# A change to a kernel

A Trainium2 kernel in Tile. Each change is traced through the code before it is run; then its result is given, and at the end why.

## The reference

~~~python
import math
import jax
import jax.numpy as jnp
from jax import lax
import numpy as np
D_MODEL = 1024
BATCH = 1
SEQ = 1024
DEPTH = 1
DEC_BATCH = 1
DEC_SEQ = 256
PAST_LEN = 128
D_CONV = D_MODEL
CONV_WIDTH = 3
D_MLSTM = D_MODEL
N_MLSTM_HEADS = 4
HEAD_DIM = D_MLSTM // N_MLSTM_HEADS
CHUNK = 128
N_GATE_SLOTS = 4
D_IN = 4 * D_CONV + 5 * D_MLSTM + N_GATE_SLOTS * N_MLSTM_HEADS + 2 * D_MODEL
EPS = 1e-6
NEG_BIG = -1e30
kernel_name = "hybrid_conv_mlstm_bidir_encoder"
def rms_norm(x, g):
    xf = x.astype(jnp.float32)
    y = xf * lax.rsqrt(jnp.mean(xf * xf, axis=-1, keepdims=True) + EPS)
    return (y * g.astype(jnp.float32)).astype(x.dtype)
def split_combined(p):
    sizes = [D_CONV, D_CONV, D_CONV, D_CONV,
             D_MLSTM, D_MLSTM, D_MLSTM, D_MLSTM, D_MLSTM,
             N_GATE_SLOTS * N_MLSTM_HEADS,
             2 * D_MODEL]
    idx = []
    acc = 0
    for s in sizes[:-1]:
        acc += s
        idx.append(acc)
    return jnp.split(p, idx, axis=-1)
def centred_dwconv3(u, w, b):
    up = jnp.pad(u, ((0, 0), (1, 1), (0, 0)))
    return up[:, :-2] * w[0] + up[:, 1:-1] * w[1] + up[:, 2:] * w[2] + b
def mlstm_chunkwise(q, k, v, i_pre, f_pre):
    bsz, seq, nh, d = q.shape
    nc = seq // CHUNK
    def chunks4(a):
        return a.reshape(bsz, nc, CHUNK, nh, d).transpose(1, 0, 3, 2, 4)
    def chunks3(a):
        return a.reshape(bsz, nc, CHUNK, nh).transpose(1, 0, 3, 2)
    logf = jax.nn.log_sigmoid(f_pre)
    mask = jnp.tril(jnp.ones((CHUNK, CHUNK), dtype=bool))
    def body(carry, inp):
        C, n, m = carry
        qc, kc, vc, ic, lfc = inp
        b = jnp.cumsum(lfc, axis=-1)
        Dlog = b[..., :, None] - b[..., None, :] + ic[..., None, :]
        Dlog = jnp.where(mask, Dlog, NEG_BIG)
        inter = b + m[..., None]
        m_t = jnp.maximum(jnp.max(Dlog, axis=-1), inter)
        Dexp = jnp.exp(Dlog - m_t[..., None])
        inter_w = jnp.exp(inter - m_t)
        S = jnp.einsum('bhtd,bhsd->bhts', qc, kc) * Dexp
        num = jnp.einsum('bhts,bhsd->bhtd', S, vc) + inter_w[..., None] * jnp.einsum('bhtd,bhde->bhte', qc, C)
        den_raw = jnp.sum(S, axis=-1) + inter_w * jnp.einsum('bhtd,bhd->bht', qc, n)
        den = jnp.maximum(jnp.abs(den_raw), jnp.exp(-m_t))
        h = num / den[..., None]
        bL = b[..., -1]
        a = bL[..., None] - b + ic
        m_new = jnp.maximum(bL + m, jnp.max(a, axis=-1))
        w = jnp.exp(a - m_new[..., None])
        decay = jnp.exp(bL + m - m_new)
        C_new = decay[..., None, None] * C + jnp.einsum('bhs,bhsd,bhse->bhde', w, kc, vc)
        n_new = decay[..., None] * n + jnp.einsum('bhs,bhsd->bhd', w, kc)
        return (C_new, n_new, m_new), h
    init = (jnp.zeros((bsz, nh, d, d), jnp.float32),
            jnp.zeros((bsz, nh, d), jnp.float32),
            jnp.zeros((bsz, nh), jnp.float32))
    _, hs = lax.scan(body, init, (chunks4(q), chunks4(k), chunks4(v), chunks3(i_pre), chunks3(logf)))
    return hs.transpose(1, 0, 3, 2, 4).reshape(bsz, seq, nh, d)
def mixer_layer(x, c, w_ada, b_ada, norm_g, w_in, b_gates, conv_w, conv_b, mh_norm_g,
                w_proj_conv, w_proj_mlstm, w_out):
    bsz, seq, _ = x.shape
    mod = c @ w_ada + b_ada
    shift, scale, gate = jnp.split(mod[:, None, :], 3, axis=-1)
    h = rms_norm(x, norm_g) * (1.0 + scale) + shift
    p = h @ w_in
    cb, cc, cx, cz, q, k, v, o, mz, gpre, gmerge = split_combined(p)
    y_conv = cb * centred_dwconv3(cc * cx, conv_w, conv_b) * jax.nn.silu(cz)
    qf = q.astype(jnp.float32).reshape(bsz, seq, N_MLSTM_HEADS, HEAD_DIM)
    kf = k.astype(jnp.float32).reshape(bsz, seq, N_MLSTM_HEADS, HEAD_DIM) * (HEAD_DIM ** -0.5)
    vf = v.astype(jnp.float32).reshape(bsz, seq, N_MLSTM_HEADS, HEAD_DIM)
    g = gpre.astype(jnp.float32).reshape(bsz, seq, N_GATE_SLOTS, N_MLSTM_HEADS) + b_gates.astype(jnp.float32)
    h_fwd = mlstm_chunkwise(qf, kf, vf, g[:, :, 0], g[:, :, 1])
    h_bwd = jnp.flip(mlstm_chunkwise(jnp.flip(qf, 1), jnp.flip(kf, 1), jnp.flip(vf, 1),
                                     jnp.flip(g[:, :, 2], 1), jnp.flip(g[:, :, 3], 1)), 1)
    hm = h_fwd + h_bwd
    hm = hm * lax.rsqrt(jnp.mean(hm * hm, axis=-1, keepdims=True) + EPS)
    hm = hm * mh_norm_g.astype(jnp.float32).reshape(N_MLSTM_HEADS, HEAD_DIM)
    hm = hm.reshape(bsz, seq, D_MLSTM).astype(x.dtype)
    y_m = jax.nn.sigmoid(o) * hm * jax.nn.silu(mz)
    g_conv, g_mlstm = jnp.split(jax.nn.sigmoid(gmerge), 2, axis=-1)
    merged = g_conv * (y_conv @ w_proj_conv) + g_mlstm * (y_m @ w_proj_mlstm)
    return x + gate * (merged @ w_out)
def setup_inputs(seed: int = 0) -> dict:
    key = jax.random.key(seed)
    ks = jax.random.split(key, 20)
    f32 = jnp.float32
    D = D_MODEL
    nrm = lambda k, shape, s: jax.random.normal(k, shape, f32) * s
    forget_base = 3.0 + jnp.linspace(0.0, 3.0, N_MLSTM_HEADS, dtype=f32)
    b_gates = jnp.stack([
        nrm(ks[0], (DEPTH, N_MLSTM_HEADS), 0.1),
        forget_base + nrm(ks[1], (DEPTH, N_MLSTM_HEADS), 0.1),
        nrm(ks[2], (DEPTH, N_MLSTM_HEADS), 0.1),
        forget_base + nrm(ks[3], (DEPTH, N_MLSTM_HEADS), 0.1),
    ], axis=1)
    return {
        "x_prompt": nrm(ks[4], (BATCH, SEQ, D), 1.0),
        "x_sample": nrm(ks[5], (DEC_BATCH, DEC_SEQ, D), 1.0),
        "c_prompt": nrm(ks[6], (BATCH, D), 1.0),
        "c_sample": nrm(ks[7], (DEC_BATCH, D), 1.0),
        "w_ada": nrm(ks[8], (DEPTH, D, 3 * D), 0.1 * D ** -0.5),
        "b_ada": nrm(ks[9], (DEPTH, 3 * D), 0.02),
        "norm_g": 1.0 + nrm(ks[10], (DEPTH, D), 0.02),
        "w_in": nrm(ks[11], (DEPTH, D, D_IN), D ** -0.5),
        "b_gates": b_gates,
        "conv_w": nrm(ks[12], (DEPTH, CONV_WIDTH, D_CONV), CONV_WIDTH ** -0.5),
        "conv_b": nrm(ks[13], (DEPTH, D_CONV), 0.02),
        "mh_norm_g": 1.0 + nrm(ks[14], (DEPTH, D_MLSTM), 0.02),
        "w_proj_conv": nrm(ks[15], (DEPTH, D_CONV, D), D_CONV ** -0.5),
        "w_proj_mlstm": nrm(ks[16], (DEPTH, D_MLSTM, D), D_MLSTM ** -0.5),
        "w_out": nrm(ks[17], (DEPTH, D, D), D ** -0.5),
        "final_norm_g": 1.0 + nrm(ks[18], (D,), 0.02),
    }
def reference(x_prompt, x_sample, c_prompt, c_sample, w_ada, b_ada, norm_g, w_in, b_gates,
              conv_w, conv_b, mh_norm_g, w_proj_conv, w_proj_mlstm, w_out, final_norm_g):
    def trunk(x, c):
        for l in range(DEPTH):
            x = mixer_layer(x, c, w_ada[l], b_ada[l], norm_g[l], w_in[l], b_gates[l], conv_w[l],
                            conv_b[l], mh_norm_g[l], w_proj_conv[l], w_proj_mlstm[l], w_out[l])
        return rms_norm(x, final_norm_g)
    y_prompt = trunk(x_prompt, c_prompt)
    y_sample = trunk(x_sample, c_sample)
    return (y_prompt, y_sample)
_drawn_inputs = setup_inputs
def setup_inputs(seed=0):
    import zlib
    import numpy as np
    out = dict(_drawn_inputs(seed))
    spreads = {}
    factors = {'b_ada': 6.929,
     'norm_g': 8.0,
     'b_gates': 4.101,
     'conv_b': 172.109,
     'mh_norm_g': 200.0,
     'w_proj_mlstm': 3.117,
     'final_norm_g': 22.149}
    for name, (base, spread) in spreads.items():
        noise = np.random.default_rng([zlib.crc32(name.encode()), seed]).standard_normal(out[name].shape)
        drawn = base * np.exp(spread * noise) if base else spread * noise
        out[name] = jnp.asarray(drawn.astype(out[name].dtype))
    for name, factor in factors.items():
        out[name] = (out[name] * factor).astype(out[name].dtype)
    return out
~~~

## The kernel

This version passes the check below. Parts that the changes do not touch are left out, as marked.

~~~python
from contextlib import ExitStack
from itertools import chain
import concourse.bass as bass
import concourse.tile as tile
from concourse import mybir
from concourse.masks import make_identity
from concourse._compat import with_exitstack
F32 = mybir.dt.float32
F32R = mybir.dt.float32r
AF = mybir.ActivationFunctionType
ALU = mybir.AluOpType
DRAM = bass.MemoryType.DRAM
PSUM = bass.MemoryType.PSUM
P = 128
D = 1024
KT = D // P
# ... lines 17 to 20 left out
NC = T // P
EPS = 1e-6
# ... lines 23 to 31 left out
def fp(ap):
    return ap.bitcast(F32)
class Board:
# ... lines 35 to 37 left out
        def __init__(self, pool, shape, dt, tag, bufs, t=None):
# ... lines 39 to 49 left out
        self.writer, self.readers, self.places = {}, {}, {}
    def buf(self, pool, shape, dt, tag, bufs, t=None):
        b = self.Buf(pool, shape, dt, tag, bufs, t)
        self.places.setdefault((id(pool), tag), []).append(b)
        return b
    def op(self, eng, us, f, r=(), w=(), after=(), low=False, slack=0.0):
        o = self.Op()
        o.eng, o.us, o.f, o.low, o.step, o.n, o.played, o.slack = eng, us, f, low, self.step, len(self.ops), False, slack
        o.before = set(after)
        for t in r:
            if t in self.writer:
                o.before.add(self.writer[t])
        for t in w:
            o.before.update(self.readers.get(t, ()))
            if t in self.writer:
                o.before.add(self.writer[t])
        for t in w:
            self.writer[t], self.readers[t] = o, []
        for t in r:
            if t not in w:
                self.readers.setdefault(t, []).append(o)
        o.before.discard(o)
        o.bufs = list(dict.fromkeys(b for t in (*r, *w) for b in (t if isinstance(t, tuple) else (t,)) if isinstance(b, self.Buf)))
        for b in o.bufs:
            b.users.append(o)
        self.ops.append(o)
        return o
    def order(self):
        free = dict.fromkeys(("PE", "DVE", "ACT", "POOL", "SP"), 0.0)
        lanes = free["SP"] = self.FIRST
        after, count = {}, {}
# ... lines 81 to 85 left out
        spare, turn, left = {}, {}, {}
# ... lines 87 to 93 left out
        at, res = {}, []
# ... lines 95 to 161 left out
):
    nc = tc.nc
    V, A, G, PE = nc.vector, nc.scalar, nc.gpsimd, nc.tensor
    dma = nc.sync.dma_start
# ... lines 166 to 173 left out
    wo = w_out[0].rearrange("(k p) n -> p k n", p=P)
    const = ctx.enter_context(tc.tile_pool(name="const", bufs=1))
    dram = ctx.enter_context(tc.tile_pool(name="dram", bufs=1, space=DRAM))
    pstack = ctx.enter_context(ExitStack())
    psA = pstack.enter_context(tc.tile_pool(name="psA", bufs=2, space=PSUM))
    a_dr = dram.tile([P, P], F32, name="a_dr")
    zc_dr = dram.tile([D, T], F32, name="zc_dr")
    gb_dr = dram.tile([2, D], F32, name="gb_dr")
    yc_dr = [dram.tile([D, T], F32, name="yc_dr" + part) for part in "HL"]
    kn_dr = dram.tile([T, D], F32, name="kn_dr")
    ex_dr = dram.tile([NH * NC // 2, P, 4 * P], F32, name="ex_dr")
    ym_dr = dram.tile([D, T], F32, name="ym_dr")
    og_dr = dram.tile([D, T], F32, name="og_dr")
    th_dr = dram.tile([2 * D, T], F32, name="th_dr")
    qT_dr = dram.tile([D, T], F32, name="qT_dr")
# ... lines 189 to 195 stand in the diff
    G.memset(masks[:], 0.0)
    G.affine_select(out=masks[:, 0, :], in_=masks[:, 0, :], pattern=[[-1, P]], compare_op=ALU.is_ge,
                    fill=NEG, base=0, channel_multiplier=1)
    G.affine_select(out=masks[:, 1, :], in_=masks[:, 1, :], pattern=[[1, P]], compare_op=ALU.is_ge,
                    fill=NEG, base=0, channel_multiplier=-1)
# ... lines 201 to 205 left out
    A.dma_start(rows[0:8, :], c_prompt.rearrange("a (r p) -> (a r) p", p=P))
    A.dma_start(rows[8:16, :], c_sample.rearrange("a (r p) -> (a r) p", p=P))
# ... lines 208 to 218 left out
    def load_pair(pool, src, ca, cb, bufs):
        raws = []
        for j in range(2):
            raw = pool.tile([P, 4, 2 * P], F32, tag="raw", bufs=bufs, name="raw")
# ... lines 223 to 229 left out
    def split_w(pool, src, eng, shape=(P, 4, P)):
        wh = pool.tile(list(shape), F32R, tag="wh", name="wh")
        wl = pool.tile(list(shape), F32R, tag="wl", name="wl")
# ... lines 233 to 235 left out
    s1 = const.tile([P, KT, 2], F32, name="s1")
    shf = const.tile([P, KT, 2], F32, name="shf")
    board = Board()
    op, buf = board.op, board.buf
    hand = ctx.enter_context(ExitStack())
    hand.enter_context(tc.manual_schedule(engines={e.engine for e in (V, A, G, PE, nc.sync)}))
    wp = ctx.enter_context(tc.tile_pool(name="wp", bufs=4))
# ... lines 243 to 255 left out
    def load(kb, dst, src, r, w, low=False):
        op("SP", kb, lambda: dma(dst(), src), r=r, w=w, low=low)
    def store(kb, dst, src, r, w=()):
# ... lines 259 to 261 left out
    def split_op(src, r, shape=(P, 4, P)):
        wh, wl = (buf(wp, list(shape), F32R, nm, 4) for nm in ("wh", "wl"))
        op("ACT", .63, lambda: A.copy(wh[:], src()), r=r, w=[wh])
        op("POOL", 1.4, lambda: G.tensor_tensor(out=wl[:], in0=src(), in1=fp(wh[:]), op=ALU.subtract), r=[*r, wh], w=[wl])
# ... lines 266 to 295 left out
    rst, ssq = (const.tile([P, NC], F32, name=nm) for nm in ("rst", "ssq"))
    GROUPS = [range(0, 3), range(3, 5), range(5, 8), range(8, 10)]
    def both_parts(nm, src, ks=range(4)):
# ... lines 299 to 303 left out
            op("DVE", .83, lambda hi=hi, lo=lo, x=x: V.tensor_tensor(out=lo(), in0=x[:], in1=fp(hi()), op=ALU.subtract),
               r=[(x, 0), (x, 1), bh], w=[bl])
    def combine(out, a, b, o=ALU.subtract):
        for i in range(4):
            op("DVE", .83, lambda i=i: V.tensor_tensor(out=out[i][:], in0=a[i][:], in1=b[i][:], op=o),
               r=[(a[i], 0), (a[i], 1), (b[i], 0), (b[i], 1)], w=[(out[i], 0), (out[i], 1)])
# ... lines 310 to 328 left out
                    op("DVE", 1.3, lambda c=c, x=x, out=out: V.tensor_tensor_reduce(
                        out=out(), in0=x(), in1=x(), op0=ALU.mult,
                        op1=ALU.add, scale=1.0, scalar=0.0, accum_out=ssq[:, c:c + 1]), r=[tok], w=[jt, ("ssq", c)])
# ... lines 332 to 335 left out
            op("DVE", .2, lambda: V.tensor_scalar(out=ssq[:, s], in0=ssq[:, s], scalar1=1.0 / D, scalar2=EPS, op0=ALU.mult,
                                                  op1=ALU.add), r=sq, w=sq)
# ... lines 338 to 348 left out
                op("DVE", .75, lambda c=c, x=x: V.tensor_scalar(out=x(), in0=x(), scalar1=rst[:, c:c + 1], scalar2=None,
                                                                op0=ALU.mult), r=[tok, ("rst", cs[0])], w=[tok])
# ... lines 351 to 365 left out
                    op("DVE", .39 + .1 * len(cs), lambda px=px, dst=dst, d0=d0, sc=sc, sh=sh: V.tensor_scalar(
                        out=dst[:, d0:d0 + tn], in0=px[:, :tn], scalar1=sc, scalar2=sh, op0=ALU.mult, op1=ALU.add),
                       r=[px, tok], w=[(dst, int(d0 > 0))])
# ... lines 369 to 373 left out
        op("DVE", .15, lambda: V.tensor_copy(cz4()[:, :, 0:2], cv_), r=[ctok], w=[ctok])
# ... lines 375 to 398 left out
        half = (lambda i: ident[:, 64 * i:64 * i + 64].rearrange("p (j r) -> p j r", r=32)[:, :, 0:2])
        op("DVE", .15, lambda: V.tensor_tensor(out=sel[:], in0=half(0), in1=half(1), op=ALU.add), w=["sel"])
# ... lines 401 to 423 left out
            op("DVE", .65, lambda: V.tensor_copy(m[:].rearrange("p a b -> p (a b)"), t[:, hf, :]), r=[(t, hf)], w=[m])
# ... lines 425 to 429 left out
        def fetch(*items):
            for it in items:
                board.step = -20
                if it[0] == "x":
                    for c in GROUPS[it[1]]:
                        load_x(c)
                    board.step = -14 if it[1] < 2 else -5
                    norm_x(GROUPS[it[1]])
                elif it[0] == "r":
                    later_rows(True)
                elif it[0] == "w":
                    load_wa(it[1])
                    board.step = -18 + it[1] // 4 * 16
                    if it[1] < 7:
                        adaln(it[1])
                else:
                    early_load(*it)
        fetch(("w", 0), ("x", 0), ("w", 1), ("w", 2), ("r",), ("x", 1), ("w", 3), (0, 8))
        B11, B21, B12, B22 = (xt[jl] for jl in ((0, 0), (1, 0), (0, 1), (1, 1)))
        lows, highs = range(4), range(4, 8)
        for kt in lows:
# ... lines 451 to 460 left out
        for kt in lows:
# ... lines 462 to 466 left out
        for kt in lows:
# ... lines 468 to 500 left out
        at[0] = 12
    def qtile():
        return buf(rp, [P, TH2], F32, "q", 5)
    def big():
        return buf(rp, [P, T], F32, "big", 2)
# ... lines 506 to 510 left out
        A.activation(out, in_, AF.Tanh, bias=zero[:, 0:1], scale=0.5)
    def times_1p(out, th, x):
        V.scalar_tensor_tensor(out=out, in0=th, scalar=1.0, in1=x, op0=ALU.add, op1=ALU.mult)
# ... lines 514 to 535 left out
        def load(self):
            ca, cb = self.cols
            self.raw = [raw_tile() for _ in range(2)]
            for j, raw in enumerate(self.raw):
                if cb == ca + P:
                    load(512, lambda raw=raw: raw[:], win[:, 4 * j:4 * j + 4, ca:ca + 2 * P], (), [(raw, 0), (raw, 1)])
                else:
                    for i, c in enumerate((ca, cb)):
                        load(256, lambda raw=raw, i=i: raw[:, :, i * P:(i + 1) * P], win[:, 4 * j:4 * j + 4, c:c + P],
                             (), [(raw, i)])
# ... lines 546 to 550 left out
        def comb(self, x, y, o=ALU.subtract):
            t = buf(cp, [P, 4, P], F32, "comb", 5)
            op("DVE", .9, lambda: V.tensor_tensor(out=t[:], in0=x(), in1=y(), op=o), r=[x.tok, y.tok], w=[t])
            f = (lambda: t[:])
            f.tok = t
            return f
# ... lines 557 to 583 left out
        def plus(acc, t, dst=None):
            dst = dst or new_q()
            op("DVE", .82, lambda: V.tensor_tensor(out=two(dst()), in0=acc[:, :, 0:TQ], in1=two(t()), op=ALU.add),
               r=[acc, t.tok], w=[dst.tok])
            return dst
        def out(self, i, acc, t, spent=False):
            dst, then = self.o[i]
            if dst is not None:
                dst = dst()
            then(self.plus(acc, t, t if spent and dst is None else dst))
# ... lines 594 to 634 left out
    todo, made, at, lasts = [], {}, [0], []
    def add(st, jobs=None):
        todo.extend((st, i) for i in (range(len(st.jobs)) if jobs is None else jobs))
# ... lines 638 to 642 left out
        st, i = todo[k]
# ... lines 644 to 646 left out
        _, mv, take = st.jobs[i]
        acc = buf(psX, [P, 2, 512], F32, "acc", 3)
# ... lines 649 to 660 left out
    def advance(until):
        for k in range(at[0], until):
            go(k)
        at[0] = until
# ... lines 665 to 703 left out
            op("POOL", 1.65, lambda: G.tensor_tensor(out=dst(), in0=dst(), in1=t(), op=ALU.mult), r=[dst.tok, t.tok], w=[dst.tok])
# ... lines 705 to 738 left out
                    op("POOL", 1.6, lambda: G.tensor_tensor(out=cv().bitcast(F32R), in0=cv(), in1=H(), op=ALU.subtract),
                       r=[cv.tok, H.tok], w=[cv.tok])
# ... lines 741 to 768 left out
        places = [big() for _ in range(2)]
# ... lines 770 to 775 left out
        def parts():
            V.tensor_copy(gw()[:, :, 0:16], graw())
            V.tensor_tensor(out=gw()[:, :, 16:32], in0=graw(), in1=fp(gw()[:, :, 0:16]), op=ALU.subtract)
# ... lines 779 to 794 left out
        gb = Slice(a, lo_)
# ... lines 796 to 801 left out
            op("DVE", .82, lambda ps=ps, g=g: V.tensor_tensor(out=two(g()[0:32, :]), in0=head(ps), in1=two(gb()[0:32, :]), op=ALU.add),
               r=[ps, gb.tok], w=[g.tok])
# ... lines 804 to 816 left out
    def recurrences():
        places = [big(), big()]
# ... lines 819 to 856 left out
        then("DVE", .25)(lambda: V.scalar_tensor_tensor(out=e[:], in0=f, scalar=-1.0, in1=f, op0=ALU.mult, op1=ALU.min))
# ... lines 858 to 896 left out
        def _():
# ... lines 898 to 911 left out
        def _():
# ... lines 913 to 919 left out
        def _():
# ... lines 921 to 925 left out
        def _():
# ... lines 927 to 939 left out
        def _():
# ... lines 941 to 949 left out
        def _():
            for t, sc in ((kind(1), 1.0), (kind(2), -1.0), (kind(3), 1.0), (dv, 1.0)):
                A.activation(t, t, AF.Exp, bias=zero[:, 0:1], scale=sc)
        then("DVE", .2)(lambda: V.tensor_scalar(out=kind(3), in0=kind(3), scalar1=KSC, scalar2=None, op0=ALU.mult))
# ... lines 954 to 956 left out
        acc = (lambda: place[:, 0:2 * P].rearrange("p (s n) -> p s n", s=2))
        tok = (place, 0)
# ... lines 959 to 975 left out
            op("DVE", .3, lambda: V.tensor_scalar(out=acc()[0:1].rearrange("p s n -> p (s n)"), in0=total[0:1, 0:2 * P],
                                                  scalar1=0.5, scalar2=None, op0=ALU.mult), r=[total], w=[tok])
# ... lines 978 to 980 left out
    def weights(i):
# ... lines 982 to 985 left out
        op("POOL", 1.35, lambda: G.tensor_tensor(out=abc(), in0=abc(), in1=masks[:].unsqueeze(2).to_broadcast([P, 2, 2, P]),
                                                 op=ALU.add), r=[place], w=[place])
        for d in range(2):
            for j in range(2):
                op("ACT", .39, lambda d=d, j=j: A.activation(abc()[:, d, j, :], abc()[:, d, j, :], AF.Exp,
                                                             bias=gx[:, d, 2 * i + j:2 * i + j + 1], scale=1.0),
                   r=[place, "pre"], w=[place])
        store(256, ex_dr[i], lambda: place[:, 0:4 * P], [place])
    sts = {n: gate_pair(n, n + 2, max(i - 2, 0), i == 0) for i, n in enumerate((0, 1, 4, 5, 8, 9))}
# ... lines 995 to 1002 left out
    ends = [len(todo)]
    for n in range(KT):
        add(og_pair(n))
        ends.append(len(todo))
    for j in range(KT):
        for st in conv_pairs(j):
            add(st)
# ... lines 1010 to 1017 stand in the diff
    board.step = at[0]
    recurrences()
    for n in range(KT):
        if n > 1:
            for i in range(NH * NC // 2):
                if i * 6 // (NH * NC // 2) == n - 2:
                    board.step = at[0] + 7 * (i * 6 % (NH * NC // 2)) // (NH * NC // 2)
                    weights(i)
        advance(ends[n + 1])
    advance(ends[9])
# ... lines 1028 to 1102 left out
    class Sweep:
        def __init__(self, h, d, p):
            self.h, self.d, self.i, self.p, self.C = h, d, h % 2, p, None
            self.order, self.first, self.has_state, self.has_query = [], set(), set(), set()
            for c0, n in SEQS[::1 - 2 * d]:
                cs = list(range(c0, c0 + n))[::1 - 2 * d]
# ... lines 1109 to 1114 left out
        def query(self, c, dst, tok):
# ... lines 1116 to 1119 left out
            def mm():
# ... lines 1121 to 1128 left out
            op("ACT", .47, lambda: A.activation(dst(), pq[:, 0:HD + 2], AF.Copy, bias=0.0,
                                                scale=gcol[:, 1, self.d, self.h, c:c + 1]), r=[pq], w=[tok])
# ... lines 1131 to 1190 left out
            def weigh(d):
                inter = 0.0
                if not self.alone(d, c):
                    inter = qcf[:, j, HD:HD + 1] if d == self.d else kept[i][:, slot(d, c), HD:HD + 1]
                V.tensor_tensor_reduce(out=abc[:, d, j, :], in0=pS[:, 0:P], in1=abc[:, d, j, :], op0=ALU.mult,
                                       op1=ALU.add, scale=KSC, scalar=inter, accum_out=den[:, j, d:d + 1])
# ... lines 1197 to 1261 left out
                def gated(db=db, py=py):
                    V.scalar_tensor_tensor(out=og[:, db, :], in0=py[:, :2 * P],
                                           scalar=mhq[:, 2 * h + db:2 * h + db + 1], in1=og[:, db, :],
                                           op0=ALU.mult, op1=ALU.mult)
# ... lines 1266 to 1270 left out
    class Filler:
# ... lines 1272 to 1300 left out
        def unit(self, after):
# ... lines 1302 to 1322 left out
            def mm(part):
                for kt in range(2 * part, 2 * part + 2):
                    wh, wl = (w[:, kt % 4, :] for w in ws[kt // 4])
# ... lines 1326 to 1357 left out
    for s in range(10 * NH + 15):
# ... lines 1359 to 1397 left out
        while fills.at < PACE[s]:
# ... lines 1399 to 1401 left out
        if s == 51:
            raws_m = [raw_tile() for _ in range(2)]
            for j, raw in enumerate(raws_m):
                load(512, lambda raw=raw: raw[:], wpm[:, 4 * j:4 * j + 4, 0:2 * P], (), [raw])
# ... lines 1406 to 1409 left out
        b.open = True
    board.play()
    for b in begun:
        b.open = False
    mstack.close()
# ... lines 1415 to 1422 stand in the diff
        k = len(banks)
        if k % 2 == 0:
            banks.append(buf(*((psO, [P, 2, 512], F32, "acc", 3) if k % 8 < 6 else (psD, [P, 2, 512], F32, "acc", 1))))
        else:
            banks.append(banks[-1])
# ... lines 1428 to 1432 left out
    B11, B21, T2 = (buf(mgp, [P, 2, 4, 512], F32R, nm, 1) for nm in ("b11", "b21", "t2"))
    ob0 = [buf(yq, [P, 2560], F32, tag, 1) for tag in ("y2", "y3")]
    for b in (*mgs[0], *mgs[1], B11, B21, T2, *ob0):
        b.open = True
    def split_into(hi, lo, src, r, wh, wl, eng="DVE"):
        op("ACT", .63, lambda: A.copy(hi(), src()), r=r, w=[wh])
        if eng == "DVE":
# ... lines 1440 to 1471 stand in the diff
        for k in range(4):
            raw = buf(thp, [P, TH2], F32, "th", 3)
            kt = 4 * n + k
            load(320, lambda raw=raw, kt=kt: raw[:], v[:, kt, 0:TH2], (), [raw], True)
            op("ACT", .8, lambda raw=raw, k=k: A.copy(y[0][:, k], raw[:]), r=[raw], w=[(y[0], k)])
            op("DVE", .83, lambda raw=raw, k=k: V.tensor_tensor(out=y[1][:, k], in0=raw[:], in1=fp(y[0][:, k]),
                                                                op=ALU.subtract), r=[raw, (y[0], k)], w=[(y[1], k)])
# ... lines 1479 to 1481 left out
    def block_weights(i):
        if i % 2 == 0:
            raws_of[i // 2] = [raw_tile() for _ in range(2)]
            n2 = blocks[i][1]
            for j, raw in enumerate(raws_of[i // 2]):
                load(512, lambda raw=raw, j=j: raw[:], wpm[:, 4 * j:4 * j + 4, n2 * P:(n2 + 2) * P], (), [raw])
# ... lines 1488 to 1490 left out
    def merge(i, y):
# ... lines 1492 to 1497 left out
        for q in range(2):
            acc, tok = bank()
            qs = slice(q * TQ, (q + 1) * TQ)
            def mm(part, acc=acc, qs=qs):
                for kt in range(2 * part, 2 * part + 2):
                    wh, wl = (w[:, kt % 4, :] for w in ws[kt // 4])
# ... lines 1504 to 1519 left out
    def flat(ap):
        return ap.rearrange("p j (g c) -> p (j g) c", g=2)
    class Tokens:
        def __init__(self, r1, r2, before):
# ... lines 1524 to 1526 left out
            for r in range(2):
                b, p0 = r1[0] // 5 if r == 0 else r2[0] // 5, self.r[r][0] % 5
# ... lines 1529 to 1533 left out
        def out_place(self, r, half):
            if self.before is None:
                b = ob0[r]
                return (lambda: b[:, half * 1024:(half + 1) * 1024].rearrange("p (k c) -> p k c", c=256)), [(b, half, j) for j in range(2)]
            ap, toks = self.before.places[r, half]
            return (lambda: ap()[:, 0:2 * self.n]), toks
        def load_x(self, r, half):
            ap, toks = self.out_place(r, half)
# ... lines 1542 to 1545 left out
        def splits(self, nm, place):
            ap, toks = place
            self.ws[nm] = []
            for j in range(self.n):
                wh, wl = (buf(wp, [P, 4, P], F32R, t, 4) for t in ("wh", "wl"))
                tok = [toks[j]] if len(toks) == self.n else toks
                split_into(lambda wh=wh: wh[:], lambda wl=wl: wl[:], lambda j=j: ap()[:, :, j * P:(j + 1) * P], tok, wh, wl)
                self.ws[nm].append((wh, wl))
        def comb(self, out, a, b, o=ALU.subtract, pool=False):
            e = G if pool else V
            op("POOL" if pool else "DVE", (1.45 if pool else .62) * self.n, lambda: e.tensor_tensor(
                out=out[0](), in0=a[0](), in1=b[0](), op=o), r=[*a[1], *b[1]], w=out[1])
        def sums(self, pool=False):
            t = o_tile("raw")
            self.x1 = (lambda: t[:, 0:4 * self.w].rearrange("p (k c) -> p k c", k=4)), [t]
            p = self.places
            self.comb(self.x1, p[1, 0], p[1, 1], ALU.add, pool)
            self.comb(p[1, 0], p[0, 0], p[1, 0], pool=pool)
            self.comb(p[0, 0], self.x1, p[0, 0])
            return t
# ... lines 1566 to 1582 stand in the diff
        def copy_out(self, dst, tag):
            t = o_tile(tag)
            for j in range(self.n):
                ap, tok = dst[j]
                op("ACT", .57, lambda j=j, ap=ap: A.copy(t[:, j * 512:(j + 1) * 512], ap()), r=[tok], w=[(t, j)])
            return t
# ... lines 1589 to 1592 left out
        def plus(self, t, dst, out=None):
            board.step = step[0] - 2
            ap, toks = self.both(dst)
            out = out or t
            ts, os = ([(x, j) for j in range(self.n)] for x in (t, out))
            op("DVE", .62 * self.n, lambda: V.tensor_tensor(
                out=self.tile(out), in0=ap(), in1=self.tile(t), op=ALU.add), r=[*toks, *ts], w=os)
            return out
        def tile(self, t):
            return t[:, 0:512 * self.n].rearrange("p (j c) -> p j c", c=512)
        def gated(self, r, half, t, src=None, square=True, pool=False):
            board.step = step[0]
            e, eng, us = (G, "POOL", 1.5 * self.n) if pool else (V, "DVE", .62 * self.n)
            g = self.gate(r, half)
            ts = [(t, j) for j in range(self.n)]
            ap, toks = self.both(src) if src else ((lambda: self.tile(t)), ts)
            op(eng, us, lambda: e.tensor_tensor(
                out=self.tile(t), in0=ap(), in1=g[0]().unsqueeze(1).to_broadcast([P, self.n, 512]), op=ALU.mult),
               r=[*toks, g[1]], w=ts)
            oap, otoks = self.out_place(r, half)
            op(eng, us, lambda: e.tensor_tensor(
                out=oap(), in0=oap(), in1=t[:, 0:512 * self.n].rearrange("p (k c) -> p k c", c=256), op=ALU.add),
               r=[*otoks, *ts], w=otoks)
            if square:
                for j in range(self.n):
                    op("ACT", .62, lambda j=j: A.activation(
                        t[:, j * 512:(j + 1) * 512].rearrange("p (g c) -> p g c", g=2), oap()[:, 2 * j:2 * j + 2], AF.Square,
                        bias=zero[:, 0:1], scale=1.0, accum_out=self.ssq[r][:, j, half:half + 1]),
                       r=otoks, w=[(t, j), (self.ssq[r], j, half)])
        def gate(self, r, half):
            if self.r[r][0] >= 8:
                return (lambda: gbs[:, half * 512:(half + 1) * 512]), (gbs, half)
            return gbc[half]
# ... lines 1626 to 1628 left out
        def norm(self, r):
            board.step = step[0] + 4
            n, ssq = self.n, self.ssq[r]
# ... lines 1632 to 1635 left out
            def newton():
                v_, q_, t_ = v[:, 0:n], q[:, 0:n], t[:, 0:n]
# ... lines 1638 to 1645 left out
            for j, c in enumerate(self.r[r]):
                for half in range(2):
                    ap, toks = self.out_place(r, half)
                    mine = toks[j:j + 1] if n == 2 else toks
                    if (r, half) in self.weighed:
                        op("ACT", .62, lambda j=j, ap=ap: A.activation(
                            ap()[:, 2 * j:2 * j + 2], ap()[:, 2 * j:2 * j + 2], AF.Copy, bias=0.0, scale=q[:, j:j + 1]),
                           r=[q, *mine], w=mine)
                    else:
                        op("DVE", .69, lambda j=j, half=half, ap=ap: V.scalar_tensor_tensor(
                            out=ap()[:, 2 * j:2 * j + 2], in0=ap()[:, 2 * j:2 * j + 2], scalar=q[:, j:j + 1],
                            in1=fng[:, half * 512:(half + 1) * 512].rearrange("p (g c) -> p g c", g=2), op0=ALU.mult, op1=ALU.mult),
                           r=[q, *mine, fng], w=mine)
                    op("SP", 256, lambda j=j, half=half, ap=ap, c=c: dma(
                        y_rows(c)[:, half * 512:(half + 1) * 512].rearrange("p (g c) -> p g c", g=2), ap()[:, 2 * j:2 * j + 2]),
                       r=mine)
    ym1 = []
    for i in range(2 * KT):
# ... lines 1664 to 1671 stand in the diff
    def o_tile(tag):
        return buf(wp, [P, 1024], F32, "raw", 3) if tag == "raw" else buf(og, [P, 1024], F32, "o", 2)
    quad0 = Tokens((5, 6), (8, 9), None)
    board.step = 10
    for half in range(2):
# ... lines 1677 to 1681 left out
    quad0.splits("a11", quad0.places[0, 0])
    x1_0 = quad0.sums()
    begun = [x1_0, *(t for w in quad0.ws["a11"] for t in w)]
    for b in begun:
        b.open = True
# ... lines 1687 to 1693 stand in the diff
    small = ctx.enter_context(tc.tile_pool(name="small", bufs=2))
# ... lines 1695 to 1703 stand in the diff
    t3 = fetch("t3")
    for half in range(2):
        op("SP", 256, lambda half=half: dma(gbs[:, half * 512:(half + 1) * 512],
                                            gb_dr[1, half * 512:(half + 1) * 512].partition_broadcast(P)), w=[(gbs, half)])
# ... lines 1708 to 1714 stand in the diff
        st.product(nm, rhs, dst, **kw)
        board.step = step[0] - 1
        step[0] += 1
    def parts(st, *nms, ahead=2):
        board.step = step[0] - 4
        for nm in nms:
            st.splits(nm, place(st, nm))
    def weigh(r, half):
        st.weighed.add((r, half))
        ap, toks = st.out_place(r, half)
        for j in range(st.n):
            mine = toks[j:j + 1] if st.n == 2 else toks
            op("POOL", 1.5, lambda j=j: G.tensor_tensor(
                out=ap()[:, 2 * j:2 * j + 2], in0=ap()[:, 2 * j:2 * j + 2], in1=fng[:, half * 512:(half + 1) * 512].rearrange("p (g c) -> p g c", g=2), op=ALU.mult),
               r=[*mine, fng], w=mine)
    for st, nxt in ((quad0, quad1), (quad1, pair)):
        st.scratch()
        b = st.banks(psO)
        do(st, "a11", B11, b)
        s1 = st.copy_out(b, "raw")
        parts(st, "a12")
        st.rest()
        parts(st, "s2")
        a = st.banks(psO)
        do(st, "a12", B21, a)
        parts(st, "s3")
        c = st.banks(psO)
        do(st, "s2", T2, c)
# ... lines 1743 to 1750 stand in the diff
        u3 = st.plus(u2, e, o_tile("raw"))
        b22 = fetch("b22")
# ... lines 1753 to 1758 stand in the diff
        parts(st, "s4")
        f = st.banks(psO)
# ... lines 1761 to 1773 stand in the diff
            t3 = fetch("t3")
# ... lines 1775 to 1831 stand in the diff
                                                          op=ALU.mult), r=[gb[i][0][1], gate0[1]], w=[(lt, i)])
        op("DVE", .42, lambda i=i, sl=sl: V.tensor_tensor(out=oap()[:, i], in0=oap()[:, i], in1=lt[:, sl], op=ALU.add),
# ... lines 1834 to 1842 stand in the diff
        V.tensor_scalar(out=t, in0=t, scalar1=-0.5, scalar2=1.5, op0=ALU.mult, op1=ALU.add)
        V.tensor_tensor(out=q, in0=t, in1=q, op=ALU.mult)
    op("ACT", .3, lambda: A.activation(q_[:], ms[:], AF.Sqrt, bias=zero[:, 0:1], scale=1.0), r=[ms], w=[q_])
# ... lines 1846 to 1855 stand in the diff
        V.tensor_tensor(out=v[:, 0:1], in0=ssq0[:, 0, 0:1], in1=ssq0[:, 0, 1:2], op=ALU.add)
        V.tensor_scalar(out=v[:, 0:1], in0=v[:, 0:1], scalar1=1.0 / D, scalar2=EPS, op0=ALU.mult, op1=ALU.add)
    op("DVE", .2, means, r=[(ssq0, 0, 0), (ssq0, 0, 1)], w=[v])
    op("ACT", .3, lambda: A.activation(q[:, 0:1], v[:, 0:1], AF.Sqrt, bias=zero[:, 0:1], scale=1.0), r=[v], w=[q])
# ... lines 1860 to 1866 stand in the diff
_INS = ['x_prompt', 'x_sample', 'c_prompt', 'c_sample', 'w_ada', 'b_ada', 'norm_g', 'w_in', 'b_gates',
        'conv_w', 'conv_b', 'mh_norm_g', 'w_proj_conv', 'w_proj_mlstm', 'w_out', 'final_norm_g']
_OUTS = [((1, 1024, 1024), 'float32'), ((1, 256, 1024), 'float32')]
def kernel(**inputs):
    import numpy as _np
# ... lines 1872 to 1881 left out
    for i, (shape, dtype) in enumerate(_OUTS):
# ... lines 1883 to 1888 left out
~~~

## The check

Each version is built for the chip and then run in the instruction-level simulator with its race detector on. The run must end, and the outputs must be finite and agree with the reference within bounds. A version can fail by a data race, a semaphore race, a deadlock, NaN or inf, wrong values, a read of memory that it has not written, or a refusal by the build. The simulator fills memory that was never written with NaN and refuses most reads of bytes that still belong to an earlier tile. Tile gives a tile its slot at its first write; tiles of one tag take their slots in the order in which the code first writes them, while other ready work may be reordered; a deadlock over slots is found when the kernel is built.

## Change 1, to the kernel above

~~~diff
--- before.py
+++ after.py
@@ -189,7 +189,7 @@
     kT_dr = dram.tile([D, T], F32, name="kT_dr")
     v_dr = dram.tile([T, D], F32, name="v_dr")
     p1_dr = dram.tile([2, P, TH2], F32, name="p1_dr")
-    late_dr = {nm: dram.tile([2, P, 4, 512], F32, name=nm + "_dr") for nm in ("t1", "t3", "t4", "b22")}
+    op_dr = {nm: dram.tile([2, P, 4, 512], F32, name=nm + "_dr") for nm in ("b11", "b21", "t2", "t1", "t3", "t4", "b22", "b12")}
     ident = const.tile([P, P], F32, name="ident")
     make_identity(nc, ident[:])
     masks = const.tile([P, 2, P], F32, name="masks")
@@ -1010,8 +1010,45 @@
     ends.append(len(todo))
     for st in head_pairs(range(1, NH)):
         add(st)
+    def out_weights():
+        for k in range(4):
+            places = [big() for _ in range(2)]
+            r11, r12, r21, r22 = raws = [((lambda b=places[i % 2], c=i // 2: b[:, c * 512:(c + 1) * 512]), (places[i % 2], i // 2))
+                                         for i in (0, 1, 2, 3)]
+            for i, (ap, tok) in enumerate(raws):
+                kt, n0 = k + 4 * (i // 2), 512 * (i % 2)
+                load(256, ap, w_out[0, kt * P:(kt + 1) * P, n0:n0 + 512], (), [tok], True)
+            for _ in range(2 - (k > 0)):
+                yield
+            def parts(nm, x):
+                wh, wl = (buf(wp, [P, 4, P], F32R, t, 4) for t in ("wh", "wl"))
+                def flat(t):
+                    return t[:].rearrange("p a b -> p (a b)")
+                op("ACT", .63, lambda: A.copy(flat(wh), x[0]()), r=[x[1]], w=[wh], low=True)
+                op("POOL", 1.4, lambda: G.tensor_tensor(out=flat(wl), in0=x[0](), in1=fp(flat(wh)), op=ALU.subtract),
+                   r=[x[1], wh], w=[wl], low=True)
+                for i, t in enumerate((wh, wl)):
+                    op("SP", 256, lambda i=i, t=t: dma(op_dr[nm][i, :, k], fp(flat(t))), r=[t], low=True)
+            def comb(out, x, y, o=ALU.subtract):
+                op("DVE", .69, lambda: V.tensor_tensor(out=out[0](), in0=x[0](), in1=y[0](), op=o), r=[x[1], y[1]], w=[out[1]],
+                   low=True)
+            yield parts("b22", r22)
+            yield parts("b12", r12)
+            comb(r22, r22, r12)
+            yield parts("t3", r22)
+            yield parts("b11", r11)
+            comb(r12, r12, r11)
+            yield parts("t1", r12)
+            yield parts("b21", r21)
+            comb(r11, r22, r11, ALU.add)
+            yield parts("t2", r11)
+            comb(r21, r21, r11)
+            yield parts("t4", r21)
     beginning()
-    advance(ends[0] - 10)
+    advance(32)
+    for _ in out_weights():
+        advance(at[0] + 1)
+    advance(ends[0] - 7)
     board.step = at[0]
     gate_inputs()
     advance(ends[0])
@@ -1415,8 +1452,6 @@
     bstack.close()
     psD, psO = (ctx.enter_context(tc.tile_pool(name=nm, bufs=n, space=PSUM)) for nm, n in (("psD", 1), ("psO", 3)))
     mgp = ctx.enter_context(tc.tile_pool(name="mgp", bufs=1))
-    prstack = ctx.enter_context(ExitStack())
-    pr = prstack.enter_context(tc.tile_pool(name="pr", bufs=7))
     zcp = hpstack.enter_context(tc.tile_pool(name="zcp", bufs=2, side="right"))
     banks = []
     def bank():
@@ -1440,32 +1475,10 @@
             op("DVE", .69, lambda: V.tensor_tensor(out=lo(), in0=src(), in1=fp(hi()), op=ALU.subtract), r=[*r, wh], w=[wl])
         else:
             op("POOL", 1.4, lambda: G.tensor_tensor(out=lo(), in0=src(), in1=fp(hi()), op=ALU.subtract), r=[*r, wh], w=[wl])
-    def prepare(k):
-        r11, r12, r21, r22 = raws = [buf(pr, [P, 512], F32, "pr", 7) for _ in range(4)]
-        for i, raw in enumerate(raws):
-            kt, n0 = k + 4 * (i // 2), 512 * (i % 2)
-            load(256, lambda raw=raw: raw[:], w_out[0, kt * P:(kt + 1) * P, n0:n0 + 512], (), [raw], True)
-        def kept_split(dst, x):
-            split_into(lambda: dst[:, 0, k], lambda: dst[:, 1, k], lambda: x[:], [x], (dst, 0, k), (dst, 1, k))
-        def away(nm, x, spent=True):
-            h = buf(pr, [P, 512], F32R, "pr", 7)
-            l = x if spent else buf(pr, [P, 512], F32R, "pr", 7)
-            split_into(lambda: h[:], lambda: l[:].bitcast(F32R), lambda: x[:], [x], h, l)
-            for i, t in enumerate((h, l)):
-                op("SP", 256, lambda i=i, t=t: dma(late_dr[nm][i, :, k], fp(t[:])), r=[t], w=[(nm, i, k)], low=True)
-        def comb(out, x, y, o=ALU.subtract):
-            op("DVE", .69, lambda: V.tensor_tensor(out=out[:], in0=x[:], in1=y[:], op=o), r=[x, y], w=[out])
-        kept_split(B11, r11)
-        kept_split(B21, r21)
-        away("b22", r22, False)
-        comb(r22, r22, r12)
-        comb(r12, r12, r11)
-        comb(r11, r22, r11, ALU.add)
-        away("t1", r12)
-        away("t3", r22)
-        kept_split(T2, r11)
-        comb(r21, r21, r11)
-        away("t4", r21)
+    def fetch_into(b, nm, ks=(0, 2), low=False):
+        for i in range(2):
+            for k in ks:
+                load(512, lambda i=i, k=k: fp(b[:, i, k:k + 2]), op_dr[nm][i, :, k:k + 2], (), [(b, i, k), (b, i, k + 1)], low)
     def second_ym(n):
         y = [buf(hp, [P, 4, TH2], F32R, ("b00", "b10")[n] + part, 1) for part in "HL"]
         v = ym_dr[:].rearrange("(k p) t -> p k t", p=P)
@@ -1566,17 +1579,17 @@
         def rest(self):
             board.step = step[0]
             self.comb(self.places[0, 1], self.places[0, 1], self.places[0, 0])
-        def product(self, nm, rhs, dst, cs=slice(0, 512)):
+        def product(self, nm, rhs, dst, cs=slice(0, 512), start=True, stop=True):
             for j in range(self.n):
                 ap, tok = dst[j]
                 wh, wl = self.ws[nm][j]
                 for k in range(4):
                     def mm(k=k, ap=ap, wh=wh, wl=wl):
                         m = ap()[:, 0:cs.stop - cs.start]
-                        PE.matmul(m, wh[:, k], rhs[:, 0, k, cs], start=k == 0, stop=False)
+                        PE.matmul(m, wh[:, k], rhs[:, 0, k, cs], start=start and k == 0, stop=False)
                         PE.matmul(m, wh[:, k], rhs[:, 1, k, cs], start=False, stop=False)
-                        PE.matmul(m, wl[:, k], rhs[:, 0, k, cs], start=False, stop=k == 3)
-                    op("PE", .72 * (cs.stop - cs.start) / 512, mm, r=[wh, wl, (rhs, 0, k), (rhs, 1, k)] + ([tok] if k else []), w=[tok])
+                        PE.matmul(m, wl[:, k], rhs[:, 0, k, cs], start=False, stop=stop and k == 3)
+                    op("PE", .72 * (cs.stop - cs.start) / 512, mm, r=[wh, wl, (rhs, 0, k), (rhs, 1, k)] + ([tok] if k or not start else []), w=[tok])
         def banks(self, pool):
             b = buf(pool, [P, 2, 512], F32, "acc", 1 if pool is psD else 3)
             return [((lambda j=j: b[:, j]), (b, j)) for j in range(2)][:self.n]
@@ -1664,8 +1677,9 @@
         board.step = i
         if i < 6 and i % 2 == 0 and i < 4:
             ym1.append(second_ym(i // 2))
-        if i in (4, 6, 9, 11):
-            prepare((4, 6, 9, 11).index(i))
+        if i in (5, 7, 9):
+            n_ = (5, 7, 9).index(i)
+            fetch_into((B11, B21, T2)[n_], ("b11", "b21", "t2")[n_], low=True)
         if i + 1 < 2 * KT:
             block_weights(i + 1)
         merge(i, ym0 if i < KT else ym1)
@@ -1687,7 +1701,6 @@
     board.play()
     for b in (*begun, *mgs[0], *mgs[1], B11, B21, T2, *ob0):
         b.open = False
-    prstack.close()
     hpstack.close()
     og = ctx.enter_context(tc.tile_pool(name="og", bufs=1))
     late = ctx.enter_context(tc.tile_pool(name="late", bufs=3, side="right"))
@@ -1695,9 +1708,7 @@
     gbs, fng = (buf(og, [P, D], F32, nm, 1) for nm in ("gbs", "fng"))
     def fetch(nm):
         b = buf(late, [P, 2, 4, 512], F32R, "late", 3)
-        for i in range(2):
-            for k in (0, 2):
-                load(512, lambda i=i, k=k: fp(b[:, i, k:k + 2]), late_dr[nm][i, :, k:k + 2], (), [(b, i, k), (b, i, k + 1)])
+        fetch_into(b, nm)
         return b
     quad1 = Tokens((0, 1), (2, 3), quad0)
     pair = Tokens((7,), (4,), quad1)
@@ -1708,7 +1719,7 @@
     t1, t4 = fetch("t1"), fetch("t4")
     load(512, lambda: fng[:], final_norm_g.partition_broadcast(P), (), [fng], True)
     def place(st, nm):
-        return {"a11": st.places[0, 0], "a12": st.places[0, 1], "a22": st.places[1, 1], "s1": getattr(st, "x1", None),
+        return {"a11": st.places[0, 0], "a12": st.places[0, 1], "a22": st.places[1, 1], "a21": st.places[1, 0], "s1": getattr(st, "x1", None),
                 "s2": st.places[0, 0], "s3": st.places[1, 0], "s4": st.places[0, 1]}[nm]
     def do(st, nm, rhs, dst, **kw):
         board.step = step[0]
@@ -1743,8 +1754,6 @@
         u2 = st.plus(s1, c, o_tile("o"))
         st.plus(s1, a)
         st.gated(0, 0, s1)
-        if st is quad1:
-            weigh(0, 0)
         parts(st, "s1")
         e = st.banks(psD)
         do(st, "s3", t3, e)
@@ -1753,6 +1762,8 @@
         parts(st, "a22")
         d = st.banks(psO)
         do(st, "s1", t1, d)
+        if st is quad1:
+            b12 = fetch("b12")
         w = st.plus(u3, d, o_tile("o"))
         st.plus(u2, d)
         st.gated(1, 1, w)
@@ -1761,13 +1772,12 @@
         do(st, "a22", t4, f)
         st.plus(u3, f)
         st.gated(1, 0, u3)
-        if st is quad1:
-            t3 = fetch("t3")
         for r, half in ((0, 0), (1, 0), (1, 1), (0, 1)):
             nxt.load_x(r, half)
         parts(nxt, "a11", ahead=1)
         board.step = step[0] - 1
-        nxt.sums(True)
+        if nxt is quad1:
+            nxt.sums()
         g = st.banks(psO)
         do(st, "s4", b22, g)
         if st is quad0:
@@ -1775,57 +1785,40 @@
         st.norm(1)
         st.plus(u2, g)
         st.gated(0, 1, u2)
-        if st is quad1:
-            weigh(0, 1)
         st.norm(0)
     st = pair
     st.scratch()
-    banks_ = [buf(pool, [P, 2, 512], F32, "acc", 1 if pool is psD else 3) for pool in (psO, psO, psO, psD)]
-    b, d, c, a, f, e, *gb = [[((lambda t=t, i=i: t[:, i]), (t, i))] for t in banks_ for i in range(2)]
+    banks_ = [buf(pool, [P, 2, 512], F32, "acc", 1 if pool is psD else 3) for pool in (psO, psO, psO)]
+    p0, p1, p2, _, *gb = [[((lambda t=t, i=i: t[:, i]), (t, i))] for t in banks_ for i in range(2)]
     def out(eng, ap, half, toks, c):
         q = y_rows(c)[:, half * 512:(half + 1) * 512].rearrange("p (g c) -> p g c", g=2)
         if eng == "ACT":
             op("ACT", .1, lambda: A.dma_start(q, ap()), r=toks)
         else:
             op("SP", 256, lambda: dma(q, ap()), r=toks)
-    do(st, "a11", B11, b)
-    s1 = st.copy_out(b, "raw")
-    parts(st, "s1", "s2")
-    do(st, "s1", t1, d)
-    t4 = fetch("t4")
-    parts(st, "a12")
-    do(st, "s2", T2, c)
-    st.rest()
-    u2 = st.plus(s1, c, o_tile("o"))
-    u4 = st.plus(u2, d, o_tile("raw"))
-    st.gated(0, 1, u4, square=False, pool=True)
-    parts(st, "s3")
-    do(st, "a12", B21, a)
-    st.plus(s1, a)
-    st.gated(0, 0, s1)
+    def both_halves(r, lhs, rhs, dst, **kw):
+        for i in range(2):
+            do(st, lhs[i], rhs[i], dst, start=i == 0, stop=i == 1, **kw)
+    left, right = ("a11", "a12"), ("a21", "a22")
+    parts(st, "a12", "a21", "a22")
+    both_halves(0, left, (B11, B21), p0)
+    st.gated(0, 0, o_tile("raw"), p0)
     weigh(0, 0)
-    parts(st, "s4")
-    do(st, "s3", t3, f)
-    u3 = st.plus(u2, f, o_tile("raw"))
-    w = st.plus(u3, d, o_tile("o"))
-    st.gated(1, 1, w)
-    weigh(1, 1)
-    st.gated(1, 0, u3, square=False)
-    parts(st, "a22")
-    do(st, "s4", b22, e)
-    t = o_tile("o")
-    st.gated(0, 1, t, e)
-    weigh(0, 1)
+    both_halves(1, right, (B11, B21), p1)
+    st.gated(1, 0, o_tile("raw"), p1)
+    weigh(1, 0)
+    both_halves(0, left, (b12, b22), p2)
+    st.gated(0, 1, o_tile("raw"), p2)
     ms, q_, t_ = (buf(small, [P, 1], F32, "l" + nm, 1) for nm in "mqt")
     ssq, ssq0 = st.ssq[1], st.ssq[0]
-    op("DVE", .1, lambda: V.tensor_scalar(out=ms[:], in0=ssq[:, 0, 1:2], scalar1=1.0 / D, scalar2=EPS, op0=ALU.mult,
-                                          op1=ALU.add), r=[(ssq, 0, 1)], w=[ms])
+    op("DVE", .1, lambda: V.tensor_scalar(out=ms[:], in0=ssq[:, 0, 0:1], scalar1=1.0 / D, scalar2=EPS, op0=ALU.mult,
+                                          op1=ALU.add), r=[(ssq, 0, 0)], w=[ms])
     lt = o_tile("raw")
-    oap, otoks = st.out_place(1, 0)
-    hap, htoks = st.out_place(1, 1)
-    gate0 = st.gate(1, 0)
+    oap, otoks = st.out_place(1, 1)
+    hap, htoks = st.out_place(1, 0)
+    gate0 = st.gate(1, 1)
     for i in range(2):
-        do(st, "a22", t4, gb[i], cs=slice(256 * i, 256 * i + 256))
+        both_halves(1, right, (b12, b22), gb[i], cs=slice(256 * i, 256 * i + 256))
         board.step = step[0] - 2
         sl = slice(256 * i, 256 * i + 256)
         op("DVE", .37, lambda i=i, sl=sl: V.tensor_tensor(out=lt[:, sl], in0=gb[i][0][0]()[:, 0:256], in1=gate0[0]()[:, sl],
@@ -1834,9 +1827,9 @@
            r=[*otoks, (lt, i)], w=otoks)
         op("DVE", .42, lambda i=i, sl=sl: V.tensor_tensor_reduce(
             out=lt[:, sl], in0=oap()[:, i], in1=oap()[:, i], op0=ALU.mult, op1=ALU.add, scale=1.0, scalar=0.0,
-            accum_out=ssq[:, 0, 2 * i:2 * i + 1]), r=otoks, w=[(lt, i), (ssq, 0, 2 * i)])
-        op("DVE", .1, lambda i=i: V.scalar_tensor_tensor(out=ms[:], in0=ssq[:, 0, 2 * i:2 * i + 1], scalar=1.0 / D, in1=ms[:],
-                                                         op0=ALU.mult, op1=ALU.add), r=[(ssq, 0, 2 * i), ms], w=[ms])
+            accum_out=ssq[:, 0, 1 + i:2 + i]), r=otoks, w=[(lt, i), (ssq, 0, 1 + i)])
+        op("DVE", .1, lambda i=i: V.scalar_tensor_tensor(out=ms[:], in0=ssq[:, 0, 1 + i:2 + i], scalar=1.0 / D, in1=ms[:],
+                                                         op0=ALU.mult, op1=ALU.add), r=[(ssq, 0, 1 + i), ms], w=[ms])
     def newton(v, q, t):
         V.reciprocal(q, q)
         V.scalar_tensor_tensor(out=t, in0=q, scalar=q, in1=v, op0=ALU.mult, op1=ALU.mult)
@@ -1846,10 +1839,10 @@
     op("DVE", .4, lambda: newton(ms[:], q_[:], t_[:]), r=[ms, q_], w=[q_, t_])
     op("ACT", .57, lambda: A.activation(hap(), hap(), AF.Copy, bias=0.0, scale=q_[:, 0:1]), r=[q_, *htoks], w=htoks)
     op("DVE", .69, lambda: V.scalar_tensor_tensor(
-        out=oap(), in0=oap(), scalar=q_[:, 0:1], in1=fng[:, 0:512].rearrange("p (g c) -> p g c", g=2), op0=ALU.mult,
+        out=oap(), in0=oap(), scalar=q_[:, 0:1], in1=fng[:, 512:1024].rearrange("p (g c) -> p g c", g=2), op0=ALU.mult,
         op1=ALU.mult), r=[q_, fng, *otoks], w=otoks)
-    out("ACT", hap, 1, htoks, 4)
-    out("SP", oap, 0, otoks, 4)
+    out("ACT", hap, 0, htoks, 4)
+    out("SP", oap, 1, otoks, 4)
     board.step = step[0] - 2
     v, q, t = (buf(small, [P, 2], F32, nm, 2) for nm in ("v", "q", "t"))
     def means():
@@ -1860,7 +1853,12 @@
     op("DVE", .4, lambda: newton(v[:, 0:1], q[:, 0:1], t[:, 0:1]), r=[v, q], w=[q, t])
     for half in range(2):
         ap, toks = st.out_place(0, half)
-        op("ACT", .57, lambda ap=ap: A.activation(ap(), ap(), AF.Copy, bias=0.0, scale=q[:, 0:1]), r=[q, *toks], w=toks)
+        if half == 0:
+            op("ACT", .57, lambda ap=ap: A.activation(ap(), ap(), AF.Copy, bias=0.0, scale=q[:, 0:1]), r=[q, *toks], w=toks)
+        else:
+            op("DVE", .69, lambda ap=ap: V.scalar_tensor_tensor(
+                out=ap(), in0=ap(), scalar=q[:, 0:1], in1=fng[:, 512:1024].rearrange("p (g c) -> p g c", g=2), op0=ALU.mult,
+                op1=ALU.mult), r=[q, fng, *toks], w=toks)
         out("SP", ap, half, toks, 7)
     board.play()
     hand.close()
~~~

### Trace

1. Hunks in order.
 - `late_dr` (4 names) becomes `op_dr` (8 names), each `[2, P, 4, 512]` F32 in DRAM.
 - New generator `out_weights()`: tag `big` (2 slots), tags `wh`/`wl` (4 slots each), stores to `op_dr[nm][i, :, k]`; `advance(ends[0] - 10)` becomes 32, then one job per yield, then `ends[0] - 7`.
 - Pool `pr` and `prepare` removed; `fetch_into` added.
 - `product` gains `start`/`stop`.
 - B11, B21 and T2 are fetched at i = 5, 7, 9; `prstack.close()` removed; `fetch` calls `fetch_into`.
 - `place` gains `a21`; some `weigh` calls go; `b12` fetched in quad1; `sums` only for quad1.
 - The pair is rewritten as plain products on three `psO` buffers; final norm halves swapped.

2. Algebra of `out_weights`. r11, r12, r21, r22 have (kt, n0) = (k,0), (k,512), (k+4,0), (k+4,512). b22 and b12 are saved raw; r22 - r12 is t3; r12 - r11 is t1, saved after b11; t3 + r11 is t2; r21 - t2 is t4. The removed `prepare` formed the same values. Places: i%2 picks the buffer and i//2 the 512 columns, 1024 of T = 1280 columns. In bounds.

3. Job counts. k = 0 yields 2 + 8 = 10 times, each later k 1 + 8 = 9, so 37 in all, and `at[0]` goes 32 to 69. Does `advance(ends[0] - 7)` move backwards? That needs `ends[0]` below 76; the lines that fill `todo` before `ends` are left out, so this stays open.

4. Slots in `out_weights`. Both `big` buffers of a trip get their loads straight after creation, and every user of trip k is recorded before trip k+1 creates its own two. `wh`/`wl` are written, read by two stores and done. No op of trip k needs a later buffer, so no cycle shows here.

5. When do the closures run? `op` stores `o.f = f` and appends `o` to `self.ops`; it does not call it. The first printed call that emits recorded ops is `board.play()`, after the `for s in range(10 * NH + 15)` loop, long after `for _ in out_weights()` has ended. So each variable that a lambda reads and that changes before the lambda runs must be bound by default or belong to a finished call of its own.
 - `A.copy(flat(wh), x[0]())`: `wh`, `x`, `flat` are locals of one call of `parts`. Correct.
 - `comb`: `out, x, y, o` are parameters. Correct.
 - Loads: `ap` binds `b` and `c` by default, and the source `w_out[0, kt * P:...]` is evaluated at the call. Correct.
 - Stores: `lambda i=i, t=t: dma(op_dr[nm][i, :, k], fp(flat(t)))`. `i` and `t` are bound and `nm` is a parameter, but `k` is the loop variable of the generator frame, read from its cell when the lambda runs.

6. Is that `k` stale? Trips: at k = 0 the b22 stores are recorded with cell k, likewise at 1, 2 and 3. The generator ends with k = 3. At `play()`, the stores recorded in trip 0 evaluate `op_dr["b22"][0, :, 3]` and `[1, :, 3]`; those of trips 1, 2 and 3 the same. In the removed `prepare(k)`, `k` was a parameter, a fresh cell per call, so the same lambda form was right there. The new `for k in range(4)` removes that. As the lambda is written, only a `play()` before each change of `k` would save it. Part of `go` is left out, but the board schedules by `board.step` and `low` over all recorded ops, and the printed code calls `play()` at phase ends.

7. What is in `op_dr` afterwards? For each of 8 names and both parts, `[:, 3, :]` is written four times and `[:, 0:3, :]` never. Nothing else printed writes `op_dr`. The four stores share one destination, tracked on the DRAM tile; no unordered access follows from the printed lines.

8. Who reads it? `fetch_into(B11, "b11", low=True)` at i = 5 does `load(512, ..., op_dr[nm][i, :, k:k + 2], ...)` for k = 0 and 2. The source there is evaluated at once, so slices 0:2 and 2:4 are truly read. Slices 0 to 2 come from DRAM never written, which the simulator holds as NaN. The tile has been written at slice 3, and no earlier tile owns these bytes. The sources for B11 k-slices 0, 1, 2 are NaN, and likewise those for B21 and T2.

9. First consumer of B11: `do(st, "a11", B11, b)` in quad0 multiplies `rhs[:, 0, k, cs]` for k = 0..3, so every column of the PSUM bank sums terms from those slices.

10. `product` flags: `both_halves` gives start True/stop False, then False/True. For k = 0 of the second half `start` is False, so it adds; the last `wl` matmul closes. Each of p0, p1, p2, gb[0], gb[1] has its own bank of 512 fp32, so by the Trainium skill's PSUM page, where a first matmul clears bits over the bank it writes, none clears another's group.

11. Late slots, 3. t3, t1, t4 fill them. b22 takes t3's after `s3`, and quad0's refetch of t3 takes b22's. In quad1 b22 again takes t3's; b12 comes after `do(st, "s1", t1, d)`, t1's last use. t4 is last used in f. No cycle.

12. Pair data. `sums` and `rest` are skipped for `pair`, so its four places keep a11, a12, a21, a22; with n = 1 the four splits use exactly four `wh` and four `wl`. Products are A11·B11 + A12·B21, A21·B11 + A22·B21, and the same with b12, b22: right. `ssq` columns 0, 1, 2: column 2 was already used as `2 * i`, so in range. Half 0 is weighed and scaled by ACT, half 1 multiplies `fng[:, 512:1024]`: consistent. Quad1's dropped `weigh` calls fall to the `fng` branch of `norm`.

13. Weighing. The late-bound `k` is certain on every schedule in which ops are played after the generator ends. Its effect is NaN from unwritten DRAM, met first at the fetch for B11. It could be named a read of unwritten memory; but such bytes are held as NaN and the refusal is described for bytes of an earlier tile, so NaN is the likelier form. The backward `advance` of step 3 is only a possibility. Expected: the build completes, and NaN appears at the `b11` fetch or in its products.

Verdict before the run: it produces NaN or inf (chance of passing: 4 in 100).

### Result

The version produced NaN or inf.

~~~text
NonfiniteError: b11_dr_77 has 131072 nan elements, 100%
~~~

## Trying a fix

Steps 5 to 8 found this fault. `b11_dr_77` is the `b11` tile; 131072 is 128 · 2 · 512, one `fetch_into` load of two k slices, all NaN. The store lambda must bind its trip's `k`; the other new closures printed already bind theirs.

~~~diff
--- before.py
+++ after.py
@@ -1029,5 +1029,5 @@
                    r=[x[1], wh], w=[wl], low=True)
                 for i, t in enumerate((wh, wl)):
-                    op("SP", 256, lambda i=i, t=t: dma(op_dr[nm][i, :, k], fp(flat(t))), r=[t], low=True)
+                    op("SP", 256, lambda i=i, t=t, k=k: dma(op_dr[nm][i, :, k], fp(flat(t))), r=[t], low=True)
             def comb(out, x, y, o=ALU.subtract):
                 op("DVE", .69, lambda: V.tensor_tensor(out=out[0](), in0=x[0](), in1=y[0](), op=o), r=[x[1], y[1]], w=[out[1]],
~~~

With `k=k` each trip stores its own slice, so the four trips fill slices 0 to 3 of both parts of all eight tiles before the fetches read them. The recorded ops, buffers and their order stay the same, so no slot or space total moves. What remains is a second fault hidden by the NaN, in the pair's direct products or the swapped halves of the last norm; steps 10 to 12 found none. Chance of passing: 90 in 100.

The patched version passed the check.

The run confirms that binding `k` was all that stood between the failing version and a pass; it was not run on a chip. The patch cures the fault: each trip now stores to its own slice. It adds no order and gives up no overlap and no part of the change. Making `k` a parameter of `parts` would serve as well. The new products, slots and norm halves passed together; no run tested them alone.

## Why change 1 failed

The deciding rule comes from the Python code: a closure reads an outer variable when it is called, not when it is recorded. In the removed `prepare(k)`, `k` was a parameter, fresh on each call, and that protected the same form of lambda. A chip would be harmed too: the weights in slices 0 to 2 would be whatever the DRAM held, and the last store would win in slice 3.

The trace in hindsight. The forecast before the first run was right. Steps 5 and 6 decided it, and steps 7 and 8 followed it to the `b11` fetch. The count in step 3, 37 yields from 32 to 69, holds. The patched version keeps it and passed, so the doubt about a backward `advance(ends[0] - 7)` did no harm there. Step 6 rested on left-out lines of `go` in taking no `play()` to run inside a single `advance`; the message and the passing run bear out that the stores ran late. The pair's products, the `late` slots and the bank flags of steps 10 to 12 are unchanged in the patched version, which passed.

To carry over. When code that records deferred lambdas moves from a function taking the index as a parameter into a generator or loop, check that every lambda that reads the index and runs later has its own copy of it, by a default argument or as a parameter of an enclosing call. Compare this with arguments evaluated at once, such as a load's source.
